# A change to a kernel

A Trainium2 kernel in raw Bass for eight cores. Each change is traced through the code before it is run; then its result is given, and at the end why.

## The inputs

From the reference program:

~~~python
D_MODEL = 1024
BATCH = 8
SEQ = 4096
DEPTH = 1
MIX_WIDTH = D_MODEL
ATT_HEAD_DIM = 64
ATT_HEADS = (MIX_WIDTH // 2) // ATT_HEAD_DIM
ATT_KV_HEADS = max(1, ATT_HEADS // 4)
ATT_GROUP = ATT_HEADS // ATT_KV_HEADS
ATT_SCALE = ATT_HEAD_DIM ** -0.5
WINDOW = 128
BLOCK = WINDOW
N_BUCKETS = 32
MAX_DISTANCE = 128
HG_DK = 128
HG_DV = 128
HG_HEADS = (MIX_WIDTH // 2) // HG_DV
CHUNK = 64
N_EXPERTS = 32
TOP_K = 4
D_FF = D_MODEL
SWIGLU_LIMIT = 7.0
SWIGLU_ALPHA = 1.702
EPS = 1e-5
ATT_Q = ATT_HEADS * ATT_HEAD_DIM
ATT_KV = ATT_KV_HEADS * ATT_HEAD_DIM
HG_K = HG_HEADS * HG_DK
HG_V = HG_HEADS * HG_DV
OUT_IN = ATT_Q + HG_V
IN_SIZES = (ATT_Q, ATT_KV, ATT_KV, HG_K, HG_K, HG_V, HG_V)
IN_COLS = sum(IN_SIZES)
IN_SPLITS = tuple(sum(IN_SIZES[:j + 1]) for j in range(len(IN_SIZES) - 1))
kernel_name = 'hymba_swa_sink_hgrn2_moe_adaln'
def setup_inputs(seed: int = 0) -> dict:
    key = jax.random.key(seed)
    ks = jax.random.split(key, 24)
    f32 = jnp.float32
    L = DEPTH
    def nrm(k, shape, scale):
        return scale * jax.random.normal(k, shape, f32)
    return {
        'x': nrm(ks[0], (BATCH, SEQ, D_MODEL), 1.0),
        'c': nrm(ks[1], (BATCH, D_MODEL), 1.0),
        'w_ada': nrm(ks[2], (L, D_MODEL, 6 * D_MODEL), 0.5 * D_MODEL ** -0.5),
        'b_ada': nrm(ks[3], (L, 6 * D_MODEL), 0.02),
        'g_mix': 1.0 + nrm(ks[4], (L, D_MODEL), 0.02),
        'w_in': nrm(ks[5], (L, D_MODEL, IN_COLS), D_MODEL ** -0.5),
        'b_in': nrm(ks[6], (L, IN_COLS), 0.02),
        'attn_sinks': nrm(ks[7], (L, ATT_HEADS), 0.5),
        'rel_bias': nrm(ks[8], (N_BUCKETS, ATT_HEADS), 0.5),
        'hg_lb': nrm(ks[9], (L + 1, HG_K), 1.0),
        'hg_norm_w': 1.0 + nrm(ks[10], (L, HG_DV), 0.02),
        'w_out': nrm(ks[11], (L, OUT_IN, D_MODEL), OUT_IN ** -0.5),
        'b_out': nrm(ks[12], (L, D_MODEL), 0.02),
        'g_ffn': 1.0 + nrm(ks[13], (L, D_MODEL), 0.02),
        'w_router': nrm(ks[14], (L, D_MODEL, N_EXPERTS), D_MODEL ** -0.5),
        'b_router': nrm(ks[15], (L, N_EXPERTS), 0.01),
        'w_gate_up': nrm(ks[16], (L, N_EXPERTS, D_MODEL, 2 * D_FF), D_MODEL ** -0.5),
        'b_gate_up': nrm(ks[17], (L, N_EXPERTS, 2 * D_FF), 0.02),
        'w_down': nrm(ks[18], (L, N_EXPERTS, D_FF, D_MODEL), D_FF ** -0.5),
        'b_down': nrm(ks[19], (L, N_EXPERTS, D_MODEL), 0.02),
        'g_final': 1.0 + nrm(ks[20], (D_MODEL,), 0.02),
    }
~~~

## The kernel

This version passes the check below. Parts that the changes do not touch are left out, as marked.

~~~python
import contextlib
import math
import numpy as np
import concourse.bass as bass
import concourse.mybir as mybir
from concourse.bass_utils import run_bass_kernel_spmd
F32 = mybir.dt.float32
BF16 = mybir.dt.bfloat16
AF = mybir.ActivationFunctionType
ALU = mybir.AluOpType
AX = mybir.AxisListType
D = 1024
NE = 32
EPS = 1e-5
ATT_SCALE = 64 ** -0.5
IN_COLS = 2816
NEG = -30000.0
PV_C, PV_GMIX, PV_GFFN, PV_BADA, PV_BIN, PV_BQ, PV_LB, PV_NW, PV_SINK, PV_BGU = 0, 8, 16, 24, 72, 94, 98, 106, 107, 111
NPV = PV_BGU + 512
TT = 256
STRIDE = 4096 + TT
NS = TT // 128
MAXT = 4 * 4096 // TT + NE // 2
HHALF = D // 2
I32 = mybir.dt.int32
U32 = mybir.dt.uint32
class _Op:
    __slots__ = ("stream", "fn", "dma", "deps", "sig", "tok", "after", "ns", "lat", "act_set", "n", "path")
OP_NS = {"pe": 230, "act": 620, "dve": 700, "pool": 1270, "sp": 80}
LAT_NS = {"pe": 250, "act": 180, "dve": 120, "pool": 180, "sp": 0}
class Sched:
    STREAMS = ("pe", "act", "dve", "pool", "sp")
    def __init__(self):
        self.ops = {s: [] for s in self.STREAMS}
        self.last_write = {}
        self.readers = {}
        self.dma_counts = {}
        self.last_dma = {}
        self.recorded = []
    def add(self, stream, fn, r=(), w=(), dma=None, ns=None, lat=None, act_set=None):
        op = _Op()
        op.ns = ns if ns is not None else (950 if stream == "pool" and dma else OP_NS[stream])
        op.lat = lat if lat is not None else (4000 if dma else LAT_NS[stream])
        op.act_set, op.n = act_set, len(self.recorded)
        self.recorded.append(op)
        op.stream, op.fn, op.dma, op.sig, op.tok = stream, fn, dma is not None, False, None
        pr = [x for x in r if x.startswith("pb")]
        if pr:
# ... lines 49 to 51 left out
        for x in r:
            d = self.last_write.get(x)
            if d is not None:
                deps[id(d)] = (d, True)
        for x in w:
            d = self.last_write.get(x)
            if d is not None and id(d) not in deps:
                deps[id(d)] = (d, False)
            for rd in self.readers.get(x, ()):
# ... lines 61 to 63 left out
        op.after = [d for d, raw in deps.values()]
# ... lines 65 to 101 left out
        free = {s: 0 for s in self.STREAMS}
# ... lines 103 to 149 left out
    def emit(self, nc, es, tag):
        for s in self.STREAMS:
            c = 0
            for op in self.ops[s]:
                if not op.dma and op.sig:
                    c += 1
                    op.tok = (("eng", s), c)
        keys = [("eng", s) for s in self.STREAMS] + [("dma", k) for k in self.dma_counts]
        sems = {}
        for k in keys:
            sems[k] = es.enter_context(nc.semaphore("%s_%s_%s" % (tag, k[0], k[1])))
        with nc.Block() as block:
            sched = self
            def run_stream(s, eng):
                waited = {}
                for op in sched.ops[s]:
                    need = {}
                    for d in op.deps:
                        k, v = d.tok
                        if k[0] == "dma" and k[1].startswith("T:"):
                            v = sched.dma_counts[k[1]]
                        if need.get(k, 0) < v:
                            need[k] = v
                    for k, v in need.items():
                        if waited.get(k, 0) < v:
                            eng.wait_ge(sems[k], v)
                            waited[k] = v
                    ins = op.fn(eng)
                    if op.dma:
                        ins.then_inc(sems[op.tok[0]], 16)
                    elif op.sig:
                        ins.then_inc(sems[op.tok[0]], 1)
                if s == "sp":
                    for k, c in sched.dma_counts.items():
                        if waited.get(("dma", k), 0) < c:
                            eng.wait_ge(sems[("dma", k)], c)
            @block.tensor
            def _(e):
                run_stream("pe", e)
            @block.scalar
            def _(e):
                run_stream("act", e)
            @block.vector
            def _(e):
                run_stream("dve", e)
            @block.gpsimd
            def _(e):
                run_stream("pool", e)
            @block.sync
            def _(e):
                run_stream("sp", e)
def moe(nc, keep, gt2bc, AB, pv, identb, cnt, w_gu, w_dn, hs, ys):
    with contextlib.ExitStack() as es:
        def sb(name, shape, dt=F32):
            return es.enter_context(nc.sbuf_tensor(name, list(shape), dt))
        def sem(name):
            return keep.enter_context(nc.semaphore("m_" + name))
        NW = 3
        WG = [sb("WG%d" % i, [128, 8, 2 * D], BF16) for i in range(NW)]
        WD = [sb("WD%d" % i, [128, 8, D], BF16) for i in range(NW)]
        hrow = sb("hrow", [128, NS, D], BF16)
        hTm = sb("hTm", [128, 8, TT], BF16)
        aTm = sb("aTm", [128, 8, TT], BF16)
        GB = sb("GB", [128, 2, TT])
        UB = sb("UB", [128, 3, TT])
        SB_ = sb("SB", [128, 2, TT])
        XB = sb("XB", [128, 2, TT])
        Y = sb("Y", [128, NS, D])
        ZT = sb("ZT", [128, HHALF], BF16)
        PG = [es.enter_context(nc.psum_tensor("pg%d" % i, [128, 512], F32)) for i in range(2)]
        PT = [es.enter_context(nc.psum_tensor("pt%d" % i, [128, 4, TT], BF16)) for i in range(2)]
        PD = [es.enter_context(nc.psum_tensor("pd%d" % i, [128, 512], F32)) for i in range(2 * NS)]
        zr, hld, hfree, hTr, tr_, gur, guf, gr, sgr, dv, actr, dr, yr, yst, wf = [
            sem(n) for n in ("zr", "hld", "hfree", "hTr", "tr", "gur", "guf", "gr", "sgr", "dv", "actr", "dr", "yr", "yst", "wf")]
        wl, wd, fl = [[sem("%s%d" % (n, i)) for i in range(NW)] for n in ("wl", "wd", "fl")]
        def take(e, s, n=1):
            e.wait_ge(s, n).then_inc(s, -n)
        def free(e, v):
            h = v.val
            if isinstance(h, bass.RegisterHandles):
                h = h.handles[0]
            e.free_register(h)
        def each_tile(e, regs, ex, body):
            for reg, c in zip(regs, (NE + ex, 2 * NE + ex)):
                e.reg_load(reg, cnt[0:1, c:c + 1])
            with e.If_ne(regs[0], 0):
                with e.Fori(0, regs[0]) as i:
                    body(NS)
                free(e, i)
            e.end_ifs()
            with e.If_ne(regs[1], 0):
                body(1)
            e.end_ifs()
        def counts(e):
            return e.alloc_register("nfull"), e.alloc_register("nhalf")
        with nc.Block() as block:
            @block.sync
            def _(e):
                regs = counts(e)
                n = e.alloc_register("nrows")
                row = e.alloc_register("row")
                frow = e.alloc_register("frow")
                def rows_at(reg, w, act):
                    v = e.snap(reg, min_val=0, max_val=NE * STRIDE - w)
                    for hsj, c0, c1 in hs:
                        act(hsj[bass.DynSlice(v, w), :], c0, c1)
                    vc = e.get_value_cache()
                    free(e, vc.lookup(v * HHALF))
                    free(e, vc.lookup(v * HHALF * 2))
                    free(e, v)
                def fill(ex):
                    e.reg_load(n, cnt[0:1, ex:ex + 1])
                    e.reg_add(frow, n, ex * STRIDE)
                    rows_at(frow, 128, lambda ap, c0, c1: e.dma_start(out=ap, in_=ZT[:, :]).then_inc(fl[ex % NW], 16))
                def load(ns):
                    take(e, hfree)
                    rows_at(row, ns * 128, lambda ap, c0, c1: e.dma_start(
                        out=hrow[:, 0:ns, c0:c1], in_=ap.rearrange("(s p) c -> p s c", p=128)).then_inc(hld, 16))
                    e.reg_add(row, row, ns * 128)
                e.wait_ge(zr, 1)
                for ex in range(NW):
                    fill(ex)
                for ex in range(NE):
                    e.wait_ge(fl[ex % NW], 32 * (ex // NW + 1))
                    e.reg_mov(row, ex * STRIDE)
                    each_tile(e, regs, ex, load)
                    if ex + NW < NE:
                        fill(ex + NW)
                take(e, hfree)
                for hsj, c0, c1 in hs:
                    e.dma_start(out=hrow[:, 0, c0:c1], in_=hsj[0:128, :]).then_inc(hld, 16)
            def transposes(e):
                take(e, hld, 32)
                for sub in range(NS):
                    for kc in range(8):
                        ins = e.transpose(out=PT[kc // 4][:, kc % 4, sub * 128:(sub + 1) * 128], in_=hrow[:, sub, kc * 128:(kc + 1) * 128], identity=identb[:, :])
                ins.then_inc(tr_, 1)
            @block.tensor
            def _(e):
                regs = counts(e)
                e.wait_ge(zr, 1)
                transposes(e)
                for ex in range(NE):
                    W, WDs = WG[ex % NW], WD[ex % NW]
                    def body(ns):
                        w = ns * 128
                        take(e, hTr)
                        for c in range(8):
                            take(e, guf)
                            for gu in range(2):
                                for kc in range(8):
                                    ins = e.matmul(PG[c % 2][:, gu * w:(gu + 1) * w], lhsT=W[:, kc, c * 256 + gu:c * 256 + 256:2], rhs=hTm[:, kc, 0:w],
                                                   start=(kc == 0), stop=(kc == 7))
                            ins.then_inc(gur, 1)
                        transposes(e)
                        for kc in range(8):
                            take(e, actr)
                            for sub in range(ns):
                                for dh in range(2):
                                    ins = e.matmul(PD[sub * 2 + dh][:, :], lhsT=aTm[:, kc, sub * 128:(sub + 1) * 128],
                                                   rhs=WDs[:, kc, dh * 512:(dh + 1) * 512], start=(kc == 0), stop=(kc == 7))
                        ins.then_inc(dr, 1)
                    e.wait_ge(wl[ex % NW], 64 * (ex // NW + 1))
                    e.wait_ge(wd[ex % NW], 32 * (ex // NW + 1))
                    each_tile(e, regs, ex, body)
            def evict_T(e):
                take(e, tr_)
                for kc in range(8):
                    ins = e.activation(out=hTm[:, kc, :], in_=PT[kc // 4][:, kc % 4, :], func=AF.Identity,
                                       scale=AB[:, 16 + kc:17 + kc], bias=AB[:, 24 + kc:25 + kc])
                ins.then_inc(hTr, 1)
                e.sem_inc(hfree, 1)
            @block.scalar
            def _(e):
                regs = counts(e)
                row = e.alloc_register("yrow")
                e.reg_mov(row, 0)
                e.sem_inc(hfree, 1)
                evict_T(e)
                def body(ns):
                    w = ns * 128
                    for c in range(8):
                        take(e, gr)
                        e.activation(out=SB_[:, c % 2, 0:w], in_=GB[:, c % 2, 0:w], func=AF.Sigmoid, scale=1.702).then_inc(sgr, 1)
                    evict_T(e)
                    take(e, yr)
                    v = e.snap(row, min_val=0, max_val=MAXT * TT - w)
                    e.dma_start(out=ys[bass.DynSlice(v, w), :].rearrange("(s p) c -> p s c", p=128), in_=Y[:, 0:ns, :]).then_inc(yst, 16)
                    vc = e.get_value_cache()
                    free(e, vc.lookup(v * D))
                    free(e, vc.lookup(v * D * 4))
                    free(e, v)
                    e.reg_add(row, row, w)
                for ex in range(NE):
                    each_tile(e, regs, ex, body)
                e.wait_ge(yst, 16)
            @block.vector
            def _(e):
                regs = counts(e)
                e.sem_inc(guf, 2)
                e.sem_inc(yst, 16)
                for ex in range(NE):
                    def body(ns):
                        w = ns * 128
                        def mul_sig(c):
                            take(e, sgr)
                            e.tensor_tensor(out=XB[:, c % 2, 0:w], in0=GB[:, c % 2, 0:w], in1=SB_[:, c % 2, 0:w], op=ALU.mult).then_inc(dv, 1)
                        def act_out(c):
                            take(e, dv)
                            e.scalar_tensor_tensor(out=aTm[:, c, 0:w], in0=UB[:, c % 3, 0:w], scalar=8.0, in1=XB[:, c % 2, 0:w],
                                                   op0=ALU.min, op1=ALU.mult).then_inc(actr, 1)
                        for c in range(8):
                            bc = PV_BGU + ex * 16 + c * 2
                            if c >= 2:
                                act_out(c - 2)
                            take(e, gur)
                            e.tensor_scalar(GB[:, c % 2, 0:w], PG[c % 2][:, 0:w], pv[:, bc:bc + 1], 7.0, op0=ALU.add, op1=ALU.min).then_inc(gr, 1)
                            e.tensor_scalar(UB[:, c % 3, 0:w], PG[c % 2][:, w:2 * w], pv[:, bc + 1:bc + 2], -6.0, op0=ALU.add, op1=ALU.max).then_inc(guf, 1)
                            if c >= 1:
                                mul_sig(c - 1)
                        mul_sig(7)
                        act_out(6)
                        act_out(7)
                        take(e, yst, 16)
                        take(e, dr)
                        for sub in range(ns):
                            for dh in range(2):
                                ins = e.tensor_tensor(out=Y[:, sub, dh * 512:(dh + 1) * 512], in0=PD[sub * 2 + dh][:, :],
                                                      in1=gt2bc[:, dh * 512:(dh + 1) * 512], op=ALU.mult)
                        ins.then_inc(yr, 1)
                    each_tile(e, regs, ex, body)
                    e.sem_inc(wf, 1)
            @block.gpsimd
            def _(e):
                def load_w(ex):
                    b = ex % NW
                    for q in range(4):
                        e.dma_start(out=WG[b][:, 2 * q:2 * q + 2, :],
                                    in_=w_gu[ex, q * 256:(q + 1) * 256, :].rearrange("(k p) n -> p k n", p=128)).then_inc(wl[b], 16)
                    for q in range(2):
                        e.dma_start(out=WD[b][:, 4 * q:4 * q + 4, :],
                                    in_=w_dn[ex, q * 512:(q + 1) * 512, :].rearrange("(k p) n -> p k n", p=128)).then_inc(wd[b], 16)
                e.memset(hrow[:, 1, :], 0.0)
                e.memset(ZT[:, :], 0.0).then_inc(zr, 1)
                for ex in range(NE):
                    if ex >= NW:
                        e.wait_ge(wf, ex - NW + 1)
                    load_w(ex)
def final(nc, keep, acc, ys, gfin, W4a, IDa, POSa, adj, iota_e, out, SEQ):
    S = Sched()
    NB = 5
    NG = 5
    NT = SEQ // 128
    with contextlib.ExitStack() as es:
        def sb(name, shape, dt=F32):
            return es.enter_context(nc.sbuf_tensor(name, list(shape), dt))
        XF = sb("XF", [128, NB, D])
        G = sb("G", [128, NG * 4, D])
        OF = sb("OF", [128, 2, D])
        SQ = sb("SQf", [128, D], BF16)
        gfbc = sb("gfbc", [128, D])
        st = sb("st", [128, 3 * NB])
        OH = sb("OHf", [128, 4 * (NT - 1), NE])
        PF = sb("PF", [128, NT, 4])
        PI = sb("PI", [128, NT, 4], I32)
        S.add("sp", lambda e: e.dma_start(out=gfbc[:, :], in_=gfin.partition_broadcast(128)), w=["gf"], dma="gf")
        def rows_of(t0, t1):
            n4 = 4 * (t1 - t0)
            oh = OH[:, 0:n4, :]
            ida, pf, pi, pos = [a[:, t0:t1, :].rearrange("p t k -> p (t k)") for a in (IDa, PF, PI, POSa)]
            pin = ["PI%d" % t for t in range(t0, t1)]
            S.add("dve", lambda e: e.tensor_tensor(out=oh, in0=iota_e.unsqueeze(1).to_broadcast([128, n4, NE]),
                                                   in1=ida.unsqueeze(2).to_broadcast([128, n4, NE]), op=ALU.is_equal), w=["OH"])
            S.add("dve", lambda e: e.tensor_tensor(out=oh, in0=oh, in1=adj[:, :].unsqueeze(1).to_broadcast([128, n4, NE]), op=ALU.mult),
                  r=["OH"], w=["OH"])
            S.add("dve", lambda e: e.tensor_reduce(out=pf, in_=oh, axis=AX.X, op=ALU.add), r=["OH"], w=["PF"])
            S.add("dve", lambda e: e.tensor_tensor(out=pi, in0=pf, in1=pos, op=ALU.add), r=["PF"], w=pin)
        def load(t):
            b = t % NB
            S.add("sp", lambda e: e.dma_start(out=XF[:, b, :], in_=acc[t * 128:(t + 1) * 128, :]), w=["X%d" % b], dma="x%d" % b)
        def gather(t):
            for k in range(4):
                gk = (t % NG) * 4 + k
                S.add("pool", lambda e, k=k, gk=gk: e.indirect_dma_start(out=G[:, gk, :], out_offset=None, in_=ys,
                                                                         in_offset=bass.IndirectOffsetOnAxis(ap=PI[:, t, k:k + 1], axis=0)),
                      r=["PI%d" % t], w=["G%d" % gk], dma="g%d" % gk)
        def combine(t):
            b = t % NB
            ss, rs, rstd = st[:, 3 * b:3 * b + 1], st[:, 3 * b + 1:3 * b + 2], st[:, 3 * b + 2:3 * b + 3]
            for k in range(4):
                gk = (t % NG) * 4 + k
                S.add("dve", lambda e, k=k, gk=gk: e.scalar_tensor_tensor(out=XF[:, b, :], in0=G[:, gk, :], scalar=W4a[:, t, k:k + 1],
                                                                          in1=XF[:, b, :], op0=ALU.mult, op1=ALU.add),
                      r=["G%d" % gk, "X%d" % b], w=["X%d" % b])
            S.add("act", lambda e: e.activation(out=SQ[:, :], in_=XF[:, b, :], func=AF.Square, accum_out=ss), r=["X%d" % b], w=["SQ", "ss%d" % b])
            S.add("act", lambda e: e.activation(out=rs, in_=ss, func=AF.Ln, scale=1.0 / D, bias=EPS), r=["ss%d" % b], w=["rs%d" % b])
            S.add("act", lambda e: e.activation(out=rstd, in_=rs, func=AF.Exp, scale=-0.5), r=["rs%d" % b], w=["rt%d" % b])
        def finish(t):
            b, o = t % NB, t % 2
            rstd = st[:, 3 * b + 2:3 * b + 3]
            S.add("dve", lambda e: e.scalar_tensor_tensor(out=OF[:, o, :], in0=XF[:, b, :], scalar=rstd, in1=gfbc[:, :], op0=ALU.mult, op1=ALU.mult),
                  r=["X%d" % b, "rt%d" % b, "gf"], w=["O%d" % o])
            S.add("act", lambda e: e.dma_start(out=out[t * 128:(t + 1) * 128, :], in_=OF[:, o, :]), r=["O%d" % o], w=["out%d" % t], dma="o%d" % o)
        rows_of(0, 1)
        rows_of(1, NT)
        for t in range(min(NB, NT)):
            load(t)
        for t in range(min(NG, NT)):
            gather(t)
        for t in range(NT):
            combine(t)
            if t + NG < NT:
                gather(t + NG)
            if t >= 1:
                finish(t - 1)
                if t - 1 + NB < NT:
                    load(t - 1 + NB)
        finish(NT - 1)
        S.emit(nc, keep, "f")
def build(SEQ=4096):
    nc = bass.Bass("TRN2", target_bir_lowering=False)
    NGRP = SEQ // 1024
    def din(name, shape):
        return nc.dram_tensor(name, list(shape), F32, kind="ExternalInput").ap()
# ... lines 474 to 482 left out
    cst = din("cst", [128, 640])
    cst2 = din("cst2", [128, 256])
    w_out = din("w_out", [D, D])
    w_router = din("w_router", [D, NE])
    brt = din("brt", [1, NE])
    w_gu = din("w_gu", [NE, D, 2 * D])
    w_dn = din("w_dn", [NE, D, D])
    b_dn = din("b_dn", [NE, D])
    gfin = din("gfin", [1, D])
    out = nc.dram_tensor("out", [SEQ, D], F32, kind="ExternalOutput").ap()
    scr = nc.dram_tensor("scr", [8, 2, 129 * 255], F32, kind="Internal").ap()
    hs = [(nc.dram_tensor("hs%d" % j, [NE * STRIDE, HHALF], BF16, kind="Internal").ap(), j * HHALF, (j + 1) * HHALF) for j in range(2)]
    ys = nc.dram_tensor("ys", [MAXT * TT, D], F32, kind="Internal").ap()
    acc = nc.dram_tensor("acc", [SEQ, D], F32, kind="Internal").ap()
    S = Sched()
    lane_stack = []
    def A(stream, fn, r=(), w=(), dma=None, **kw):
        if lane_stack:
            lane_stack[-1].append((stream, fn, tuple(r), tuple(w), dma, kw))
        else:
            S.add(stream, fn, r=r, w=w, dma=dma, **kw)
    def record(*calls):
        lane_stack.append([])
        for f, *args in calls:
            f(*args)
        return lane_stack.pop()
    def weave(*lanes):
        lanes = [ln for ln in lanes if ln]
        pos = [0] * len(lanes)
        while True:
            live = [i for i in range(len(lanes)) if pos[i] < len(lanes[i])]
            if not live:
                break
            i = min(live, key=lambda j: pos[j] / len(lanes[j]))
            stream, fn, r, w, dm, kw = lanes[i][pos[i]]
            A(stream, fn, r=r, w=w, dma=dm, **kw)
            pos[i] += 1
    with contextlib.ExitStack() as keep, contextlib.ExitStack() as es:
        def sbk(name, shape, dt=F32):
            return keep.enter_context(nc.sbuf_tensor(name, list(shape), dt))
        def sb(name, shape, dt=F32):
            return es.enter_context(nc.sbuf_tensor(name, list(shape), dt))
        def psum(name, shape, dt=F32):
            return es.enter_context(nc.psum_tensor(name, list(shape), dt))
        NTOK = SEQ // 128
        NSL = SEQ // 512
        gt2bc = sbk("gt2bc", [128, D])
        pv = sbk("pv", [128, NPV])
        identb = sbk("identb", [128, 128], BF16)
        cnt = sbk("cnt", [1, 3 * NE], I32)
        W4a = sbk("W4a", [128, NTOK, 4])
        IDa = sbk("IDa", [128, NTOK, 4])
        POSa = sbk("POSa", [128, NTOK, 4])
        cst2t = sbk("cst2t", [128, 256])
        adj = sbk("adj", [128, NE])
        AB = sbk("AB", [128, 32])
        x1 = sb("x1", [128, 2, D])
        x3 = sb("x3", [128, 4, D])
        xn = sb("xn", [128, 2, D], BF16)
        hT = sb("hT", [128, 8, 512], BF16)
        hx = sb("hx", [128, 2, D], BF16)
        RING = 4
        ring = sb("ring", [128, RING, 8, 256], BF16)
        Wd = sb("Wd", [128, 8, D], BF16)
        HG = sb("HG", [128, 12, 512])
        G2 = sb("G2", [128, 9, 512])
        AT = sb("AT", [128, 2, 512])
        den = sb("den", [128, 2, 256])
        PTb = sb("PTb", [128, 4, 512], BF16)
        BS = sb("BS", [128, 7, 512], BF16)
        XSb = sb("XSb", [128, 4, 512], BF16)
        E = sb("E", [128, 2, 8, 128])
# ... lines 555 to 575 left out
        KDT = sb("KDT", [128, 4, 128], BF16)
        state = sb("state", [128, 4, 128])
        ST = sb("ST", [128, 7, 128])
        statebf = sb("statebf", [128, 4, 128], BF16)
        SBF = sb("SBF", [128, 7, 128], BF16)
        comb = sb("comb", [128, 2, NE])
        CT = sb("CT", [32, 128])
# ... lines 583 to 585 left out
        PB = [psum("pb%d" % i, [128, 512]) for i in range(7)]
        PBh = psum("pbh", [128, 1024], BF16)
        N0, N1, S0, AV, G0, G1, R0 = range(7)
        def pbn(i):
            return "pb%d" % i
        lbd, lb, oml, esink = sm[:, 8:12], sm[:, 12:16], sm[:, 16:20], sm[:, 20:24]
        def rings(n):
            c = [0]
            def nxt():
                c[0] += 1
                return (c[0] - 1) % n
            return nxt
# ... lines 598 to 600 left out
        DQ0, E0, EB0, BC0, EK0, OS0 = 0, 2, 4, 6, 7, 8
        def dma(eng, out_, in_, r=(), w=(), key=None, **kw):
            A(eng, lambda e: e.dma_start(out=out_, in_=in_), r=r, w=w, dma=key, **kw)
        def v3(ap, c=4):
            return ap.rearrange("p (c q) -> p c q", c=c)
        def lowp(fn):
            def g(e):
                with nc.allow_low_precision("sum of masked terms with one non-zero, or small integers"):
                    return fn(e)
            return g
        def hg(i):
            return HG[:, i, :]
        def g2(i):
            return G2[:, i, :]
        HGN = ["hg%d" % i for i in range(12)]
# ... lines 616 to 725 left out
        def stats(xt, xres, junk, jres, col, tag):
            c0 = sm[:, col:col + 1]
            A("act", lambda e: e.activation(out=junk, in_=xt, func=AF.Square, accum_out=c0), r=xres, w=jres + ["ss" + tag], ns=1250)
            A("act", lambda e: e.activation(out=c0, in_=c0, func=AF.Ln, scale=1.0 / D, bias=EPS), r=["ss" + tag], w=["ss" + tag], ns=200, act_set="ex")
            A("act", lambda e: e.activation(out=c0, in_=c0, func=AF.Exp, scale=-0.5), r=["ss" + tag], w=["ss" + tag], ns=200, act_set="ex")
            return c0
        def load_w(blk):
            k = w_next()
            dma("pool", ring[:, k, :, :], w_in[:, blk * 256:(blk + 1) * 256].rearrange("(kc p) n -> p kc n", p=128), w=["ring%d" % k], key="ring%d" % k, lat=6000)
            return k
        def fm(k, c0, pb):
            for kc in range(8):
                A("pe", lambda e, kc=kc: e.matmul(PB[pb][:, :], lhsT=ring[:, k, kc, c0:c0 + 128], rhs=hT[:, kc, :], start=(kc == 0), stop=(kc == 7)),
                  r=["ring%d" % k] + ["hT%d" % t for t in range(2)], w=[pbn(pb)])
        def nbank():
            return (N0, N1)[nb_next()]
        def gbank():
            return (G0, G1)[gb_next()]
# ... lines 744 to 815 left out
        def attention(s):
            p = s % 2
            for i in range(4):
# ... lines 819 to 837 left out
                for hf in range(2):
# ... lines 839 to 860 left out
                    A("dve", lambda e, d=d, hf=hf, i=i: e.tensor_tensor(out=aT[:, hf * 2:hf * 2 + 2, i * 128:(i + 1) * 128], in0=v3(PB[AV][:, 0:256], 2),
                                                                       in1=v3(den[:, d, :], 2), op=ALU.mult),
                      r=[pbn(AV), "den%d" % d], w=["aT"], ns=420)
        def halves(ap, BL):
            q = ap.rearrange("p (n j) -> p n j", j=BL)
            return q[:, :, BL // 2:BL], q[:, :, 0:BL // 2]
        def hgrn(s, h):
            p = s % 2
            slot = h
            QF, GS, SG = hg(slot), hg(4 + slot), hg(8 + slot)
# ... lines 871 to 968 left out
        def outproj(s):
            for i in range(4):
                t = s * 4 + i
                dma("sp", x3[:, i, :], x[t * 128:(t + 1) * 128, :], w=["x3_%d" % i], key="xb%d" % i)
                for dh in range(2):
                    pb = nbank()
                    mms = [(aT[:, c, i * 128:(i + 1) * 128], Wd[:, c, dh * 512:(dh + 1) * 512], ["aT", "Wd0"]) for c in range(4)]
                    mms += [(mTh[:, h, i * 128:(i + 1) * 128], Wd[:, 4 + h, dh * 512:(dh + 1) * 512], ["mTh%d" % h, "Wd1"]) for h in range(4)]
                    mms += [(onesb[0:1, :], rows[0:1, dh * 512:(dh + 1) * 512], ["onesb", "rows0"])]
                    for n_, (l_, r_, res) in enumerate(mms):
                        A("pe", lambda e, l_=l_, r_=r_, pb=pb, st_=(n_ == 0), sp_=(n_ == len(mms) - 1): e.matmul(PB[pb][:, :], lhsT=l_, rhs=r_, start=st_, stop=sp_),
                          r=res, w=[pbn(pb)])
                    A("dve", lambda e, pb=pb, dh=dh, i=i: e.tensor_tensor(out=x3[:, i, dh * 512:(dh + 1) * 512], in0=PB[pb][:, :],
                                                                       in1=x3[:, i, dh * 512:(dh + 1) * 512], op=ALU.add),
                      r=[pbn(pb), "x3_%d" % i], w=["x3_%d" % i])
        LG, M8, NM, SMC, EX = rt[:, 0:32], rt[:, 32:40], rt[:, 40:41], rt[:, 41:42], rt[:, 44:48]
        OH, OW, RK = rt[:, 64:192], rt[:, 192:320], rt[:, 320:352]
        I8, POSI = iu[:, 0:8], iu[:, 8:12]
        iota_e, ebase = cst2t[:, 128:160], cst2t[:, 160:192]
        def ke(ap):
            return ap.rearrange("p (k e) -> p k e", k=4)
        def ek(ap):
            return ap.rearrange("p (k e) -> p e k", k=4)
        def overk(ap):
            return ap.unsqueeze(1).to_broadcast([128, 4, NE])
        def overe(ap):
            return ap.unsqueeze(2).to_broadcast([128, 4, NE])
        def router(t):
            i = t % 4
            xt, xr = x3[:, i, :], "x3_%d" % i
            b = t % 2
            hxn = "hx%d" % b
            cb, cbn = comb[:, b, :], "comb%d" % b
            W4, IF4, POS = W4a[:, t, :], IDa[:, t, :], POSa[:, t, :]
            for q in range(2):
# ... lines 1004 to 1007 left out
                A("act", lambda e, q=q: e.copy(out=xT[:, q * 4:(q + 1) * 4, :], in_=v3(PB[R0][:, :])), r=[pbn(R0)], w=["xT%d" % q])
            rstd = stats(xt, [xr], hx[:, b, :], [hxn], 26 + b, "r%d" % b)
            A("act", lambda e: e.activation(out=hx[:, b, :], in_=xt, func=AF.Copy, scale=rstd), r=[xr, "ssr%d" % b], w=[hxn], ns=1150)
            for kc in range(8):
                A("pe", lambda e, kc=kc: e.matmul(PB[R0][:, 0:NE], lhsT=xT[:, kc, :], rhs=wr[:, kc, :], start=(kc == 0), stop=(kc == 7)),
                  r=["xT%d" % (kc // 4), "wr"], w=[pbn(R0)], ns=250)
            A("dve", lambda e: e.scalar_tensor_tensor(out=LG, in0=PB[R0][:, 0:NE], scalar=rstd, in1=brbc[:, :], op0=ALU.mult, op1=ALU.add),
              r=[pbn(R0), "brbc", "ssr%d" % b], w=["LG"], ns=200)
            A("dve", lambda e: e.max(out=M8, in_=LG), r=["LG"], w=["M8"], ns=200)
            A("dve", lambda e: e.max_index(out=I8, in_max=M8, in_values=LG), r=["LG", "M8"], w=["I8"], ns=280)
            A("dve", lambda e: e.tensor_scalar(NM, M8[:, 0:1], -1.0, None, op0=ALU.mult), r=["M8"], w=["NM"], ns=140)
            A("act", lambda e: e.activation(out=EX, in_=M8[:, 0:4], func=AF.Exp, bias=NM), r=["M8", "NM"], w=["EX"], ns=250, act_set="ex")
            A("dve", lambda e: e.tensor_copy(out=IF4, in_=I8[:, 0:4]), r=["I8"], w=["IF4"], ns=170)
            A("dve", lambda e: e.tensor_tensor(out=ke(OH), in0=overk(iota_e), in1=overe(IF4), op=ALU.is_equal), r=["IF4", "cst2"], w=["OH"], ns=290)
            A("dve", lowp(lambda e: e.tensor_reduce(out=selb[:, 0, :], in_=ek(OH), axis=AX.X, op=ALU.add)), r=["OH"], w=["sel"], ns=380)
            A("pe", lambda e: e.matmul(PB[R0][:, 0:NE], lhsT=utri[:, :], rhs=selb[:, 0, :], start=True, stop=False), r=["utri", "sel"], w=[pbn(R0)], ns=100)
            A("pe", lambda e: e.matmul(PB[R0][:, 0:NE], lhsT=onesb[:, :], rhs=selb[:, 1, :], start=False, stop=True), r=["onesb", "selsum"], w=[pbn(R0)], ns=100)
            A("dve", lambda e: e.tensor_tensor(out=RK, in0=PB[R0][:, 0:NE], in1=ebase, op=ALU.add), r=[pbn(R0), "cst2"], w=["RK"], ns=190)
            A("dve", lowp(lambda e: e.tensor_tensor(out=selb[:, 1, :], in0=selb[:, 1, :], in1=selb[:, 0, :], op=ALU.add)), r=["sel", "selsum"], w=["selsum"], ns=170)
            A("dve", lambda e: e.tensor_tensor(out=ke(OW), in0=ke(OH), in1=overk(RK), op=ALU.mult), r=["OH", "RK"], w=["OW"], ns=290)
            A("dve", lambda e: e.tensor_reduce(out=POS, in_=ke(OW), axis=AX.X, op=ALU.add), r=["OW"], w=["POS"], ns=290)
            A("dve", lambda e: e.tensor_copy(out=POSI, in_=POS), r=["POS"], w=["POSI"], ns=250)
            A("dve", lambda e: e.reduce_sum(out=SMC, in_=EX, axis=AX.X), r=["EX"], w=["SMC"], ns=150)
            A("dve", lambda e: e.reciprocal(out=SMC, in_=SMC), r=["SMC"], w=["SMC"], ns=160)
            A("dve", lambda e: e.tensor_scalar(W4, EX, SMC, None, op0=ALU.mult), r=["EX", "SMC"], w=["W4"], ns=230)
            A("dve", lambda e: e.tensor_tensor(out=ke(OW), in0=ke(OH), in1=overe(W4), op=ALU.mult), r=["OH", "W4"], w=["OW"], ns=330)
            A("dve", lambda e: e.tensor_reduce(out=cb, in_=ek(OW), axis=AX.X, op=ALU.add), r=["OW"], w=[cbn], ns=370)
            for k in range(4):
                for hsj, c0, c1 in hs:
                    A("pool", lambda e, k=k, hsj=hsj, c0=c0, c1=c1: e.indirect_dma_start(
                        out=hsj, out_offset=bass.IndirectOffsetOnAxis(ap=POSI[:, k:k + 1], axis=0), in_=hx[:, b, c0:c1], in_offset=None),
                      r=[hxn, "POSI"], w=["hs_%d_%d_%d" % (t, k, c0)], dma="hx%d" % b, ns=1150)
            A("pe", lambda e: e.transpose(out=PB[R0][0:32, 0:128], in_=cb, identity=ident32[:, :]), r=[cbn, "id32"], w=[pbn(R0)], ns=250)
            A("act", lambda e: e.copy(out=CT[:, :], in_=PB[R0][0:32, 0:128]), r=[pbn(R0)], w=["CT"], ns=300)
            for dh in range(2):
                A("pe", lambda e, dh=dh: e.matmul(PB[R0][:, :], lhsT=CT[:, :], rhs=bdn[:, dh * 512:(dh + 1) * 512], start=True, stop=True),
                  r=["CT", "bdn"], w=[pbn(R0)], ns=1000)
                A("dve", lambda e, dh=dh: e.tensor_tensor(out=xt[:, dh * 512:(dh + 1) * 512], in0=PB[R0][:, :], in1=xt[:, dh * 512:(dh + 1) * 512], op=ALU.add),
                  r=[pbn(R0), xr], w=[xr])
            dma("sp", acc[t * 128:(t + 1) * 128, :], xt, r=[xr], w=["acc%d" % t], key="ac%d" % i)
        def routers(s):
            for i in range(4):
                router(s * 4 + i)
        def zeros(s):
            nz = (MAXT - 4 * SEQ // TT) // NSL
            for j in range(4 * SEQ // TT + s * nz, 4 * SEQ // TT + (s + 1) * nz):
                for q in range(NS):
                    dma("sp", ys[j * TT + q * 128:j * TT + (q + 1) * 128, :].rearrange("p (a c) -> p a c", c=128),
                        zt[:, :].unsqueeze(1).to_broadcast([128, 8, 128]), r=["zt"], key="T:zy")
        def heads(s):
            for h in range(4):
                hgrn(s, h)
# ... lines 1060 to 1065 left out
            if s + 1 < NSL:
                lane_i += [(norm_in, s + 1), (qkv, s + 1), (inproj, s + 1, 0)]
            lane_r = [(zeros, s)]
            if s > 0:
                lane_r += [(routers, s - 1)]
            weave(record((heads, s)), record(*lane_i), record(*lane_r))
            outproj(s)
        routers(NSL - 1)
        A("pe", lambda e: e.matmul(PB[R0][:, 0:NE], lhsT=onesb[:, :], rhs=selb[:, 1, :], start=True, stop=True), r=["onesb", "selsum"], w=[pbn(R0)])
        CN, NB, NH, NT, CU = [x1[:, 1, j * NE:(j + 1) * NE] for j in range(5)]
        q3 = x1[:, 0, :].rearrange("p (e j) -> p e j", j=32)
        A("dve", lambda e: e.tensor_copy(out=CN, in_=PB[R0][:, 0:NE]), r=[pbn(R0)], w=["x1_1"])
        A("dve", lambda e: e.tensor_tensor(out=q3, in0=CN.unsqueeze(2).to_broadcast([128, NE, 32]),
                                           in1=cst2t[:, 192:224].unsqueeze(1).to_broadcast([128, NE, 32]), op=ALU.is_gt),
          r=["x1_1", "cst2"], w=["x1_0"])
        A("dve", lambda e: e.tensor_reduce(out=NT, in_=q3, axis=AX.X, op=ALU.add), r=["x1_0"], w=["x1_1"])
        A("dve", lambda e: e.tensor_reduce(out=NB, in_=q3[:, :, 1:32:2], axis=AX.X, op=ALU.add), r=["x1_0"], w=["x1_1"])
        A("dve", lambda e: e.scalar_tensor_tensor(out=NH, in0=NB, scalar=-2.0, in1=NT, op0=ALU.mult, op1=ALU.add), r=["x1_1"], w=["x1_1"])
        A("dve", lambda e: e.tensor_copy(out=cnt[:, :], in_=x1[0:1, 1, 0:3 * NE]), r=["x1_1"], w=["cnt"])
        A("dve", lambda e: e.tensor_tensor_scan(out=CU, data0=onesf[:, 0:NE], data1=NT, initial=0.0, op0=ALU.mult, op1=ALU.add),
          r=["x1_1", "onesf"], w=["x1_1"])
        A("dve", lambda e: e.tensor_tensor(out=CU, in0=CU, in1=NT, op=ALU.subtract), r=["x1_1"], w=["x1_1"])
        A("dve", lambda e: e.scalar_tensor_tensor(out=adj[:, :], in0=CU, scalar=128.0, in1=ebase, op0=ALU.mult, op1=ALU.subtract),
          r=["x1_1", "cst2"], w=["adj"])
        S.order(2600)
        S.emit(nc, keep, "a")
        es.close()
        moe(nc, keep, gt2bc, AB, pv, identb, cnt, w_gu, w_dn, hs, ys)
        final(nc, keep, acc, ys, gfin, W4a, IDa, POSa, adj, iota_e, out, SEQ)
    return nc
def _t5_bucket(dist):
    n = np.maximum(dist, 0)
    nf = np.maximum(n, 1).astype(np.float32)
    large = 16 + (np.log(nf / np.float32(16)) / np.float32(math.log(128 / 16)) * np.float32(16)).astype(np.int32)
    large = np.minimum(large, 31)
    return np.where(n < 16, n, large)
def _static_tables():
    oh = np.zeros((32, 2, 255), np.float32)
    neg = np.zeros((8, 2, 255), np.float32)
    for u in range(255):
        if u <= 127:
            oh[_t5_bucket(np.array(u)), 1, u] = 1.0
            neg[:, 0, u] = NEG
        else:
            oh[_t5_bucket(np.array(u - 127)), 0, u] = 1.0
            neg[:, 1, u] = NEG
    cst = np.zeros((128, 640), np.float32)
    cst[:, 0:128] = np.eye(128, dtype=np.float32)
    s = np.arange(128)[:, None]
    t = np.arange(128)[None, :]
    cst[:, 128:256] = ((s // 8 == t // 8) & (t >= s)).astype(np.float32)
    for li, BL in enumerate((16, 32, 64)):
        cst[:, 256 + li * 128:384 + li * 128] = ((s // BL == t // BL) & (t % BL >= BL // 2) & (s % BL < BL // 2)).astype(np.float32)
    cst2 = np.zeros((128, 256), np.float32)
    cst2[:, 0:128] = (s < t).astype(np.float32)
    cst2[:, 128:160] = np.arange(32, dtype=np.float32)
    cst2[:, 160:192] = np.arange(32, dtype=np.float32) * STRIDE
    cst2[:, 192:224] = 128 * np.arange(32, dtype=np.float32)
    return oh.reshape(32, 510), neg.reshape(8, 510), cst, cst2
def _pack_pvec(b, c, g_mix, b_ada, b_in, g_ffn, hg_lb, hg_norm_w, attn_sinks, b_gate_up):
    pvv = np.zeros((128, NPV), np.float32)
    pvv[:, PV_C:PV_C + 8] = c[b].reshape(8, 128).T
    pvv[:, PV_GMIX:PV_GMIX + 8] = g_mix[0].reshape(8, 128).T
    pvv[:, PV_GFFN:PV_GFFN + 8] = g_ffn[0].reshape(8, 128).T
    pvv[:, PV_BADA:PV_BADA + 48] = b_ada[0].reshape(48, 128).T
    pvv[:, PV_BIN:PV_BIN + 22] = b_in[0].reshape(22, 128).T
    bq = b_in[0][0:512].reshape(8, 64)
    for cc in range(4):
        pvv[0:64, PV_BQ + cc] = bq[cc]
        pvv[64:128, PV_BQ + cc] = bq[4 + cc]
    pvv[:, PV_LB:PV_LB + 8] = hg_lb.reshape(2, 4, 128).transpose(2, 0, 1).reshape(128, 8)
    pvv[:, PV_NW] = hg_norm_w[0]
    pvv[0:64, PV_SINK:PV_SINK + 4] = attn_sinks[0][None, 0:4]
    pvv[64:128, PV_SINK:PV_SINK + 4] = attn_sinks[0][None, 4:8]
    pvv[:, PV_BGU:PV_BGU + 512] = b_gate_up[0].reshape(32, 8, 128, 2).transpose(2, 0, 1, 3).reshape(128, 512)
    return pvv
_NC_CACHE = {}
def run(inputs, SEQ=4096, cores=8):
    f = lambda a: np.ascontiguousarray(np.asarray(a, dtype=np.float32))
    x = f(inputs["x"])
    oh, neg, cst, cst2 = _static_tables()
    b_in = f(inputs["b_in"])
    rowsin = np.zeros((2, D), np.float32)
    rowsin[0] = f(inputs["b_out"])[0]
    rowsin[1, 0:128] = b_in[0][640:768]
    rowsin[1, 128:640] = b_in[0][1792:2304]
    cols = [hd * 64 + np.arange(64) for c in range(4) for hd in (c, 4 + c)] + [np.arange(512, 768), np.arange(1792, 2304)]
    for p in range(2):
        cols += [base + p * 256 + np.arange(256) for base in (768, 2304, 1280)]
    w_in = np.ascontiguousarray(f(inputs["w_in"])[0][:, np.concatenate(cols)])
    shared = dict(
        w_ada=f(inputs["w_ada"])[0], w_in=w_in, bada=f(inputs["b_ada"]), rowsin=rowsin, relb=f(inputs["rel_bias"]), ohb=oh, negb=neg, cst=cst, cst2=cst2,
        w_out=f(inputs["w_out"])[0], w_router=f(inputs["w_router"])[0], brt=f(inputs["b_router"]).reshape(1, NE),
        w_gu=f(inputs["w_gate_up"])[0], w_dn=f(inputs["w_down"])[0], b_dn=f(inputs["b_down"])[0], gfin=f(inputs["g_final"]).reshape(1, D))
    in_maps = []
    for b in range(cores):
        m = dict(shared)
        m["x"] = np.ascontiguousarray(x[b, :SEQ])
        m["pvec"] = _pack_pvec(b, f(inputs["c"]), f(inputs["g_mix"]), f(inputs["b_ada"]), b_in, f(inputs["g_ffn"]), f(inputs["hg_lb"]),
                               f(inputs["hg_norm_w"]), f(inputs["attn_sinks"]), f(inputs["b_gate_up"]))
# ... lines 1166 to 1170 left out
def kernel(**inputs):
    res = run(inputs, SEQ=4096, cores=8)
    return np.stack([np.asarray(r["out"], dtype=np.float32) for r in res.results], axis=0)
~~~

## The check

Each version is built for the chip and then run in the instruction-level simulator with its race detector on. The run must end, and the outputs must be finite and agree with the reference within bounds. A version can fail by a data race, a semaphore race, a deadlock, NaN or inf, wrong values, a read of memory that it has not written, or a refusal by the build. The simulator fills memory that was never written with NaN and refuses most reads of bytes that still belong to an earlier tile. The race detector takes semaphore waits and drains, with what follows from them, as order. Queue order serves between TensorE's matmuls and transposes, except in the row-tile case below; on another engine it does not order a compute instruction's write after an earlier compute instruction's read, whatever the distance. It also counts as data races, when nothing orders them, two engines on one PSUM bank and 32-partition quadrant, reads included; two matmuls from different row tiles of one tiling mode into one bank and quadrant; and two Pool instructions in which different Q7 cores both read or both write the same 16 partitions, the cores being counted from each operand's start partition. A wait on an engine's compute instruction covers its earlier compute instructions. Most reads of SBUF or PSUM bytes last written under another tensor's name are refused, padding included.

## Change 1, to the kernel above

~~~diff
--- before.py
+++ after.py
@@ -18,10 +18,9 @@
 PV_C, PV_GMIX, PV_GFFN, PV_BADA, PV_BIN, PV_BQ, PV_LB, PV_NW, PV_SINK, PV_BGU = 0, 8, 16, 24, 72, 94, 98, 106, 107, 111
 NPV = PV_BGU + 512
 TT = 256
-STRIDE = 4096 + TT
+STRIDE = 4096
 NS = TT // 128
 MAXT = 4 * 4096 // TT + NE // 2
-HHALF = D // 2
 I32 = mybir.dt.int32
 U32 = mybir.dt.uint32
 class _Op:
@@ -198,7 +197,7 @@
             @block.sync
             def _(e):
                 run_stream("sp", e)
-def moe(nc, keep, gt2bc, AB, pv, identb, cnt, w_gu, w_dn, hs, ys):
+def moe(nc, keep, gt2bc, AB, pv, identb, cnt, pad, w_gu, w_dn, hs, ys):
     with contextlib.ExitStack() as es:
         def sb(name, shape, dt=F32):
             return es.enter_context(nc.sbuf_tensor(name, list(shape), dt))
@@ -215,7 +214,7 @@
         SB_ = sb("SB", [128, 2, TT])
         XB = sb("XB", [128, 2, TT])
         Y = sb("Y", [128, NS, D])
-        ZT = sb("ZT", [128, HHALF], BF16)
+        ZT = sb("ZT", [128, D], BF16)
         PG = [es.enter_context(nc.psum_tensor("pg%d" % i, [128, 512], F32)) for i in range(2)]
         PT = [es.enter_context(nc.psum_tensor("pt%d" % i, [128, 4, TT], BF16)) for i in range(2)]
         PD = [es.enter_context(nc.psum_tensor("pd%d" % i, [128, 512], F32)) for i in range(2 * NS)]
@@ -246,40 +245,26 @@
             @block.sync
             def _(e):
                 regs = counts(e)
-                n = e.alloc_register("nrows")
                 row = e.alloc_register("row")
-                frow = e.alloc_register("frow")
-                def rows_at(reg, w, act):
-                    v = e.snap(reg, min_val=0, max_val=NE * STRIDE - w)
-                    for hsj, c0, c1 in hs:
-                        act(hsj[bass.DynSlice(v, w), :], c0, c1)
+                def load(ns):
+                    w = ns * 128
+                    take(e, hfree)
+                    v = e.snap(row, min_val=0, max_val=NE * STRIDE - w)
+                    e.dma_start(out=hrow[:, 0:ns, :], in_=hs[bass.DynSlice(v, w), :].rearrange("(s p) c -> p s c", p=128)).then_inc(hld, 16)
                     vc = e.get_value_cache()
-                    free(e, vc.lookup(v * HHALF))
-                    free(e, vc.lookup(v * HHALF * 2))
+                    free(e, vc.lookup(v * D))
+                    free(e, vc.lookup(v * D * 2))
                     free(e, v)
-                def fill(ex):
-                    e.reg_load(n, cnt[0:1, ex:ex + 1])
-                    e.reg_add(frow, n, ex * STRIDE)
-                    rows_at(frow, 128, lambda ap, c0, c1: e.dma_start(out=ap, in_=ZT[:, :]).then_inc(fl[ex % NW], 16))
-                def load(ns):
-                    take(e, hfree)
-                    rows_at(row, ns * 128, lambda ap, c0, c1: e.dma_start(
-                        out=hrow[:, 0:ns, c0:c1], in_=ap.rearrange("(s p) c -> p s c", p=128)).then_inc(hld, 16))
-                    e.reg_add(row, row, ns * 128)
+                    e.reg_add(row, row, w)
                 e.wait_ge(zr, 1)
-                for ex in range(NW):
-                    fill(ex)
                 for ex in range(NE):
-                    e.wait_ge(fl[ex % NW], 32 * (ex // NW + 1))
+                    e.wait_ge(fl[ex % NW], 16 * (ex // NW + 1))
                     e.reg_mov(row, ex * STRIDE)
                     each_tile(e, regs, ex, load)
-                    if ex + NW < NE:
-                        fill(ex + NW)
                 take(e, hfree)
-                for hsj, c0, c1 in hs:
-                    e.dma_start(out=hrow[:, 0, c0:c1], in_=hsj[0:128, :]).then_inc(hld, 16)
+                e.dma_start(out=hrow[:, 0, :], in_=hs[0:128, :]).then_inc(hld, 16)
             def transposes(e):
-                take(e, hld, 32)
+                take(e, hld, 16)
                 for sub in range(NS):
                     for kc in range(8):
                         ins = e.transpose(out=PT[kc // 4][:, kc % 4, sub * 128:(sub + 1) * 128], in_=hrow[:, sub, kc * 128:(kc + 1) * 128], identity=identb[:, :])
@@ -391,10 +376,17 @@
                                     in_=w_dn[ex, q * 512:(q + 1) * 512, :].rearrange("(k p) n -> p k n", p=128)).then_inc(wd[b], 16)
                 e.memset(hrow[:, 1, :], 0.0)
                 e.memset(ZT[:, :], 0.0).then_inc(zr, 1)
+                def fill(ex):
+                    e.indirect_dma_start(out=hs, out_offset=bass.IndirectOffsetOnAxis(ap=pad[:, ex:ex + 1], axis=0),
+                                         in_=ZT[:, :], in_offset=None).then_inc(fl[ex % NW], 16)
+                e.wait_ge(zr, 1)
+                fill(0)
                 for ex in range(NE):
                     if ex >= NW:
                         e.wait_ge(wf, ex - NW + 1)
                     load_w(ex)
+                    if ex + 1 < NE:
+                        fill(ex + 1)
 def final(nc, keep, acc, ys, gfin, W4a, IDa, POSa, adj, iota_e, out, SEQ):
     S = Sched()
     NB = 5
@@ -491,7 +483,7 @@
     gfin = din("gfin", [1, D])
     out = nc.dram_tensor("out", [SEQ, D], F32, kind="ExternalOutput").ap()
     scr = nc.dram_tensor("scr", [8, 2, 129 * 255], F32, kind="Internal").ap()
-    hs = [(nc.dram_tensor("hs%d" % j, [NE * STRIDE, HHALF], BF16, kind="Internal").ap(), j * HHALF, (j + 1) * HHALF) for j in range(2)]
+    hs = nc.dram_tensor("hs", [NE * STRIDE, D], BF16, kind="Internal").ap()
     ys = nc.dram_tensor("ys", [MAXT * TT, D], F32, kind="Internal").ap()
     acc = nc.dram_tensor("acc", [SEQ, D], F32, kind="Internal").ap()
     S = Sched()
@@ -536,6 +528,7 @@
         cst2t = sbk("cst2t", [128, 256])
         adj = sbk("adj", [128, NE])
         AB = sbk("AB", [128, 32])
+        pad = sbk("pad", [128, NE], I32)
         x1 = sb("x1", [128, 2, D])
         x3 = sb("x3", [128, 4, D])
         xn = sb("xn", [128, 2, D], BF16)
@@ -1033,10 +1026,9 @@
             A("dve", lambda e: e.tensor_tensor(out=ke(OW), in0=ke(OH), in1=overe(W4), op=ALU.mult), r=["OH", "W4"], w=["OW"], ns=330)
             A("dve", lambda e: e.tensor_reduce(out=cb, in_=ek(OW), axis=AX.X, op=ALU.add), r=["OW"], w=[cbn], ns=370)
             for k in range(4):
-                for hsj, c0, c1 in hs:
-                    A("pool", lambda e, k=k, hsj=hsj, c0=c0, c1=c1: e.indirect_dma_start(
-                        out=hsj, out_offset=bass.IndirectOffsetOnAxis(ap=POSI[:, k:k + 1], axis=0), in_=hx[:, b, c0:c1], in_offset=None),
-                      r=[hxn, "POSI"], w=["hs_%d_%d_%d" % (t, k, c0)], dma="hx%d" % b, ns=1150)
+                A("pool", lambda e, k=k: e.indirect_dma_start(
+                    out=hs, out_offset=bass.IndirectOffsetOnAxis(ap=POSI[:, k:k + 1], axis=0), in_=hx[:, b, :], in_offset=None),
+                  r=[hxn, "POSI"], w=["hs_%d_%d" % (t, k)], dma="hx%d" % b, ns=1150)
             A("pe", lambda e: e.transpose(out=PB[R0][0:32, 0:128], in_=cb, identity=ident32[:, :]), r=[cbn, "id32"], w=[pbn(R0)], ns=250)
             A("act", lambda e: e.copy(out=CT[:, :], in_=PB[R0][0:32, 0:128]), r=[pbn(R0)], w=["CT"], ns=300)
             for dh in range(2):
@@ -1072,7 +1064,8 @@
             outproj(s)
         routers(NSL - 1)
         A("pe", lambda e: e.matmul(PB[R0][:, 0:NE], lhsT=onesb[:, :], rhs=selb[:, 1, :], start=True, stop=True), r=["onesb", "selsum"], w=[pbn(R0)])
-        CN, NB, NH, NT, CU = [x1[:, 1, j * NE:(j + 1) * NE] for j in range(5)]
+        CN, NB, NH, NT, CU, P0, P1 = [x1[:, 1, j * NE:(j + 1) * NE] for j in range(7)]
+        prow, spare = cst2t[:, 224:225], x1[:, 1, 7 * NE:7 * NE + 1]
         q3 = x1[:, 0, :].rearrange("p (e j) -> p e j", j=32)
         A("dve", lambda e: e.tensor_copy(out=CN, in_=PB[R0][:, 0:NE]), r=[pbn(R0)], w=["x1_1"])
         A("dve", lambda e: e.tensor_tensor(out=q3, in0=CN.unsqueeze(2).to_broadcast([128, NE, 32]),
@@ -1087,10 +1080,19 @@
         A("dve", lambda e: e.tensor_tensor(out=CU, in0=CU, in1=NT, op=ALU.subtract), r=["x1_1"], w=["x1_1"])
         A("dve", lambda e: e.scalar_tensor_tensor(out=adj[:, :], in0=CU, scalar=128.0, in1=ebase, op0=ALU.mult, op1=ALU.subtract),
           r=["x1_1", "cst2"], w=["adj"])
+        A("dve", lambda e: e.tensor_scalar(P1, CN, 4096.0, 4096.0, op0=ALU.is_lt, op1=ALU.mult), r=["x1_1"], w=["x1_1"])
+        A("dve", lambda e: e.scalar_tensor_tensor(out=P1, in0=P1, scalar=-1.0, in1=ebase, op0=ALU.add, op1=ALU.add), r=["x1_1", "cst2"], w=["x1_1"])
+        A("dve", lambda e: e.tensor_reduce(out=spare, in_=P1, axis=AX.X, op=ALU.max), r=["x1_1"], w=["x1_1"])
+        A("dve", lambda e: e.tensor_scalar(P0, CN, prow, None, op0=ALU.add), r=["x1_1", "cst2"], w=["x1_1"])
+        A("dve", lambda e: e.tensor_scalar(P1, P0, 4096.0, None, op0=ALU.is_lt), r=["x1_1"], w=["x1_1"])
+        A("dve", lambda e: e.tensor_tensor(out=P0, in0=P0, in1=ebase, op=ALU.add), r=["x1_1", "cst2"], w=["x1_1"])
+        A("dve", lambda e: e.tensor_scalar(P0, P0, spare, None, op0=ALU.subtract), r=["x1_1"], w=["x1_1"])
+        A("dve", lambda e: e.tensor_tensor(out=P0, in0=P0, in1=P1, op=ALU.mult), r=["x1_1"], w=["x1_1"])
+        A("dve", lambda e: e.tensor_scalar(pad[:, :], P0, spare, None, op0=ALU.add), r=["x1_1"], w=["pad"])
         S.order(2600)
         S.emit(nc, keep, "a")
         es.close()
-        moe(nc, keep, gt2bc, AB, pv, identb, cnt, w_gu, w_dn, hs, ys)
+        moe(nc, keep, gt2bc, AB, pv, identb, cnt, pad, w_gu, w_dn, hs, ys)
         final(nc, keep, acc, ys, gfin, W4a, IDa, POSa, adj, iota_e, out, SEQ)
     return nc
 def _t5_bucket(dist):
@@ -1120,6 +1122,7 @@
     cst2[:, 0:128] = (s < t).astype(np.float32)
     cst2[:, 128:160] = np.arange(32, dtype=np.float32)
     cst2[:, 160:192] = np.arange(32, dtype=np.float32) * STRIDE
+    cst2[:, 224] = np.arange(128, dtype=np.float32)
     cst2[:, 192:224] = 128 * np.arange(32, dtype=np.float32)
     return oh.reshape(32, 510), neg.reshape(8, 510), cst, cst2
 def _pack_pvec(b, c, g_mix, b_ada, b_in, g_ffn, hg_lb, hg_norm_w, attn_sinks, b_gate_up):
~~~

### Trace

1. The diff, hunk by hunk.
- Constants: `STRIDE` goes from 4352 to 4096, and `HHALF` goes.
- `moe` signature: gains `pad`.
- `ZT`: grows from 512 to 1024 bf16 columns.
- Sync block: `fill`, `rows_at`, `n` and `frow` go. `load` issues one DMA per tile. The `fl` wait goes from 32 to 16 per use, and the final dummy load is one DMA.
- PE: `take(e, hld, 16)` replaces 32.
- Pool: `fill` becomes an indirect scatter of `ZT` into `hs` at `pad[:, ex]`. `fill(0)` comes first, then `fill(ex + 1)` after `load_w(ex)`.
- `hs`: one DRAM tensor [131072, 1024] bf16.
- `pad`: a new [128, 32] int32 buffer in `keep`.
- Router: four scatters per token tile instead of eight.
- Tail: new names P0, P1, `prow`, `spare`, and nine DVE operations.
- `cst2[:, 224]` holds 0..127.

2. Stride. Is every position still inside its region? `ebase` is e*4096, and an expert can hold at most 4096 tokens, so its rows are e*4096 to e*4096+4095. A count of 4096 gives 16 tiles of 256, ending exactly at the region end. `max_val=NE * STRIDE - w` is 130816 for w=256, the last full tile of expert 31. Positions stay below 2^24 and are exact in fp32.

3. Tail arithmetic. For CN=500 in all experts, `P1` is 4096, then 4095+ebase, and the maximum is 131071, which is `spare`. `P0` = 500+p, below 4096, so `P1` = 1. Then `P0` = 500+p+ebase-131071, multiplied by 1, and adding `spare` gives ebase+500+p. Where CN+p reaches 4096, the product is 0 and the row is `spare`. `spare` is the last row of a region whose count is below 4096, so it holds no token, and duplicates write zero over zero. Counts total 16384, so at least 28 of the 32 experts lie below 4096.

4. Names and columns. `CN..P1` take columns 0 to 223 of `x1[:, 1, :]`, and `spare` takes column 224, so nothing overlaps. `cnt` copies columns 0 to 95 (CN, NB, NH), which the new operations do not alter. All of them name `x1_1`, so `Sched` adds dependencies. The load of `cst2t` is in an omitted part; its other columns up to 223 are consumed under `cst2`, and no verdict is placed on the unseen line. The operands are SBUF fp32 with [128,1] pointer scalars, which VectorE accepts. The int32 output is of the same kind as the existing `POSI` copy.

5. Does `pad` reach the Pool DMA written? It is written in the first block, and `moe` opens its own `nc.Block()` after that one ends, as with `cnt`. It lives in `keep`, so `es.close()` does not release it.

6. Space in `moe`. WG is 98304 and WD is 49152. hrow, hTm and aTm total 12288. GB, UB, SB and XB total 9216, Y is 8192 and ZT is 2048, giving 179200 bytes. The kept tensors add about 10 KB. That is below the roughly 208 KiB usable per partition.

7. Are the tile rows written before they are read? Expert e reads up to 128*ceil(n/128), which is less than n+128, and `fill(e)` covers n to n+127. A count of 500 reads 512 rows and fills 500 to 627. For the final dummy read `hs[0:128]`, either tokens or the fill cover the rows. Reads of expert e and the scatter for e+1 lie in different 4096-row regions, so the actual addresses are disjoint.

8. `ZT` and `zr`. Pool now waits `zr` at 1 before `fill(0)`, and this follows the memset's own increment. Sync and PE also use `wait_ge(zr, 1)` and never decrement. This closes the producer side of the DMA's source.

9. `hld`. Each load increments by 16 and PE takes 16. The next load takes `hfree`, which ACT increments after `take(e, tr_)`, and `tr_` follows the PE transposes that took `hld`. Only one load is in flight per take, and 16+16-16 never mixes. The scheme balances at the dummy load too: its one DMA gives 16.

10. `fl`. `fl[0]` serves experts 0, 3, 6 and so on. Sync waits `16 * (ex // NW + 1)`: 16 for expert 0 and 32 for expert 3. The removed `fill(ex + NW)` stood on sync after `wait_ge(fl[ex % NW], ...)`, so the second fill on a semaphore followed the first one's wait. Is there a replacement for that order on Pool?

11. First trips on Pool: `fill(0)` (+16 on fl[0]); ex=0: `load_w(0)`, `fill(1)` (fl[1]); ex=1: `load_w(1)`, `fill(2)` (fl[2]); ex=2: `load_w(2)`, `fill(3)` (+16 on fl[0]). The guard `if ex >= NW` is false for ex 0, 1 and 2, so no wait at all stands between `fill(0)` and `fill(3)`. The first `wf` wait comes at ex=3, after `fill(3)` has been issued.

12. Can something else order them? The DMAs share the Pool queue, but the Trainium skill's DMA page says that a semaphore shared by two DMAs in flight can reach its threshold through a mix of engine completions, and that completions across the 16 engines are not ordered. So sync's `wait_ge(fl[0], 16)` for expert 0 can be met by, say, 12 engine increments of `fill(0)` and 4 of `fill(3)`. Nothing on Pool waits for sync. The six weight DMAs per expert in between use `wl` and `wd`, and Pool waits on neither. The suspicion stands.

13. Middle trip, ex=5: Pool waits wf >= 3, so DVE has finished experts 0 to 2, then `fill(6)` adds to fl[0]. Expert 3's wait for 32, or the increments which that wait counts, must come before it. DVE's last tile of expert 2 takes `dr`, which PE raises after the `transposes(e)` of expert 3's first tile, and those need sync's load after `wait_ge(fl[0], 32)`. With tiles present, this orders `fill(6)` behind that wait. The last fill, `fill(31)` at ex=30, waits wf >= 28, and expert 28's wait on fl[1] comes before it in the same way. Only the first reuse, fill 0 against fill 3, escapes for ordinary counts.

14. Remaining places. `load_w` still waits on `wf` for buffer reuse, unchanged. Register freeing uses `v * D` and `v * D * 2`, matching a 1024-column bf16 row. The router scatters keep `dma="hx%d"`, and the `hx` reuse waits on their total.

15. Weighing. The index arithmetic, zero coverage, capacity and tile handshakes close. The open fault is fl[0]: a wait for 16 that increments of `fill(0)` and `fill(3)` can jointly meet, present in the program structure whatever the counts. In the simulator the values would probably be right, since `fill(0)` is issued long before. The possible stale read of `hs` padding follows from the same hole and ranks behind it. The forecast is a semaphore race reported on `fl0`.

Verdict before the run: it fails with a semaphore race (chance of passing: 14 in 100).

### Result

The version failed with a semaphore race.

~~~text
SemaphoreRace: Pool (I-36836) increments semaphore 167:m_fl0 from 16 to 32 and is not ordered after SP (I-15805)'s wait for it >= 16, which can be met by Pool (I-36812) (incremented it to 16) and also by this update: on hardware the wait may pass after either.
~~~

## Trying a fix

Steps 10 to 12 found this fault. I-36812 is `fill(0)`, which raises `m_fl0` to 16; I-36836 is `fill(3)`, which raises it to 32; I-15805 is sync's wait for expert 0. A repair must order each fill after the previous fill's landed count on its semaphore.

~~~diff
--- before.py
+++ after.py
@@ -378,4 +378,6 @@
                 e.memset(ZT[:, :], 0.0).then_inc(zr, 1)
                 def fill(ex):
+                    if ex >= NW:
+                        e.wait_ge(fl[ex % NW], 16 * (ex // NW))
                     e.indirect_dma_start(out=hs, out_offset=bass.IndirectOffsetOnAxis(ap=pad[:, ex:ex + 1], axis=0),
                                          in_=ZT[:, :], in_offset=None).then_inc(fl[ex % NW], 16)
~~~

Pool now waits for 16 on `fl[0]` before `fill(3)` and for 32 before `fill(6)`, so every later increment follows those that sync's wait counted. The awaited fills are already issued, so the wait cannot deadlock, and no semaphore or buffer is added. The remaining risk is a hidden data race: a scatter into `hs` beside sync's reads, if rows are not judged by actual address. That weighs less than the clear closure. Chance of passing: 84 in 100.

The patched version passed the check.

The run confirms that the added wait clears the race and leaves the checked outputs within bounds; the patched version was not run on a chip. It cures the fault: each reuse of an `fl` semaphore follows the previous fill's full count, whether or not the expert has tiles. Pool now stands at that wait before it issues the weight loads behind it. The scatter on Pool is kept. The sentence above that a repair "must order each fill after the previous fill's landed count on its semaphore" is too strict: ordering `fill(3)` after sync's wait for expert 0 would also remove this race.

## Why change 1 failed

The DMA page of the Trainium skill gives the chip's reason for the rule: DMA engines finish independently, so two DMAs in flight on one semaphore can fill a count jointly, and expert 0's tiles could then be read before its padding rows have landed. Before the change, sync issued `fill(ex + NW)` itself, after its own wait on that semaphore. Whether outputs would change was not run.

The trace in hindsight. The forecast was right. Step 11 decided it, and step 12 tied it to the shared count. Step 13 rightly found later reuse ordered when tiles are present; the patched version does not depend on tiles.

Step 7 is false in "Reads of expert e and the scatter for e+1 lie in different 4096-row regions": rows with CN+p of 4096 or more go to `spare`, which can lie in expert e's region. If expert 31 holds 4096 tokens, `fill(31)` writes row 126975, the last row of expert 30, and sync reads that row where expert 30 holds more than 3968 tokens. Step 3 is false in "`spare` is the last row of a region whose count is below 4096, so it holds no token": a full expert enters the maximum as ebase-1, so if experts 30 and 31 both hold 4096 tokens, `spare` is 126975, the last row of expert 30, and the scatters would write zeros over its token. The failure does not turn on this, the patch leaves it as it was, and such counts were not run.

The space sum recounts to 179200, the kept tensors to 10172 bytes. Step 4 left the `cst2t` load open as an omitted line; the pass supports it.

To carry over. When DMAs that rotate over N semaphores move to another queue, find for each reuse, the first above all, what orders the new increment after the consumer's previous wait or after the increments which that wait counted. Here a guard of depth `NW` on the weights did not cover fills issued one ahead; a wait on the fill's own semaphore did.
